# A change to a kernel

A Trainium2 kernel in Tile for eight cores. Each change is traced through the code before it is run; then its result is given, and at the end why.

## The inputs

From the reference program:

~~~python
D_MODEL = 2048
BATCH = 1
SEQ = 512
DEPTH = 1
HEAD_DIM = 128
D_MIX = D_MODEL
D_CONV = D_MIX // 4
D_FOX = (3 * D_MIX) // 8
D_NSA = D_MIX - D_CONV - D_FOX
H_FOX = D_FOX // HEAD_DIM
H_NSA = D_NSA // HEAD_DIM
NSA_KV_HEADS = 2
NSA_GROUP = H_NSA // NSA_KV_HEADS
NSA_KV_DIM = NSA_KV_HEADS * HEAD_DIM
CONV_WIDTH = 3
Q_BLOCK = 128
CMP_LEN = 32
CMP_STRIDE = 16
CMP_HIDDEN = 256
SEL_LEN = 64
SEL_TOPK = 16
WINDOW = 512
REL_BUCKETS = 32
REL_MAX_DIST = 128
NORM_EPS = 1e-6
NEG_BIG = -1e30
FORCED_SCORE = 1e4
N_IN = 4 * D_CONV + 4 * D_FOX + H_FOX + 2 * D_NSA + 6 * NSA_KV_DIM + 3 * H_NSA
kernel_name = "hybrid_conv_fox_nsa_trunk"
_drawn_inputs = setup_float32
def setup_float32(seed: int = 0) -> dict:
    key = jax.random.key(0)
    ks = jax.random.split(key, 18)
    f32 = jnp.float32
    def nrm(k, shape, sc):
        return jax.random.normal(k, shape, f32) * sc
    flat_cmp = CMP_LEN * HEAD_DIM
    return {
        'x': nrm(ks[0], (BATCH, SEQ, D_MODEL), 1.0),
        'c': nrm(ks[1], (BATCH, D_MODEL), 1.0),
        'w_ada': nrm(ks[2], (DEPTH, D_MODEL, 3 * D_MODEL), 0.5 * D_MODEL ** -0.5),
        'b_ada': nrm(ks[3], (DEPTH, 3 * D_MODEL), 0.02),
        'pre_norm': 1.0 + nrm(ks[4], (DEPTH, D_MODEL), 0.05),
        'post_norm': 1.0 + nrm(ks[5], (DEPTH, D_MODEL), 0.05),
        'w_in': nrm(ks[6], (DEPTH, D_MODEL, N_IN), D_MODEL ** -0.5),
        'b_forget': jax.random.uniform(ks[7], (DEPTH, H_FOX), f32, 1.0, 4.0),
        'conv_w': nrm(ks[8], (DEPTH, CONV_WIDTH, D_CONV), CONV_WIDTH ** -0.5),
        'cmp_pe_k': nrm(ks[9], (DEPTH, CMP_LEN, HEAD_DIM), 0.5),
        'cmp_w1_k': nrm(ks[10], (DEPTH, flat_cmp, CMP_HIDDEN), flat_cmp ** -0.5),
        'cmp_w2_k': nrm(ks[11], (DEPTH, CMP_HIDDEN, HEAD_DIM), 2.0 * CMP_HIDDEN ** -0.5),
        'cmp_pe_v': nrm(ks[12], (DEPTH, CMP_LEN, HEAD_DIM), 0.5),
        'cmp_w1_v': nrm(ks[13], (DEPTH, flat_cmp, CMP_HIDDEN), flat_cmp ** -0.5),
        'cmp_w2_v': nrm(ks[14], (DEPTH, CMP_HIDDEN, HEAD_DIM), 2.0 * CMP_HIDDEN ** -0.5),
        'w_out': nrm(ks[15], (DEPTH, D_MIX, D_MODEL), D_MIX ** -0.5),
        'rel_bias': nrm(ks[16], (REL_BUCKETS, H_NSA), 0.5),
    }
def setup_float32(seed=0):
    import zlib
    import numpy as np
    out = dict(_drawn_inputs(seed))
    spreads = {}
    factors = {'post_norm': 3.658, 'cmp_pe_k': 3.112}
    for name, (base, spread) in spreads.items():
        noise = np.random.default_rng([zlib.crc32(name.encode()), seed]).standard_normal(out[name].shape)
        drawn = base * np.exp(spread * noise) if base else spread * noise
        out[name] = __import__('jax').numpy.asarray(drawn.astype(out[name].dtype))
    for name, factor in factors.items():
        out[name] = (out[name] * factor).astype(out[name].dtype)
    return out
def setup_inputs():
    return {k: jnp.asarray(v).astype(jnp.bfloat16) for k, v in setup_float32(0).items()}
~~~

## The kernel

This version passes the check below. Parts that the changes do not touch are left out, as marked.

~~~python
import math
import numpy as np
import concourse.bass as bass
from concourse import mybir
from concourse.kernels.custom_comms.operand import DstId, remote_transfer
from concourse.libnrt import PhysicalAddress, get_dma_mask_from_physical, logical_to_physical_core_id
F32 = mybir.dt.float32
BF = mybir.dt.bfloat16
AF = mybir.ActivationFunctionType
OP = mybir.AluOpType
AX = mybir.AxisListType
GROUP = [list(range(8))]
NEG = -1.0e30
SCALE = 128 ** -0.5
def input_shard_spec():
    c8 = ("core_a", "core_b", "hbm")
    return {
        "x": (None, c8, None),
        "c": (None, c8),
        "w_ada": (None, c8, None),
        "w_out": (None, None, c8),
        "cmp_w1_k": (None, None, ("core_b", "hbm")),
        "cmp_w1_v": (None, None, ("core_b", "hbm")),
    }
def _bucket(n):
    n = np.maximum(n, 0)
    nf = np.maximum(n, 16).astype(np.float32)
    large = 16 + (np.log(nf / np.float32(16)).astype(np.float32) / np.float32(math.log(8.0))
                  * np.float32(16)).astype(np.int32)
    return np.where(n < 16, n, np.minimum(large, 31))
def _tables():
# ... lines 32 to 38 left out
    rev = np.eye(32)[::-1]
    def put(blocks):
        t = np.zeros((128, 128))
        for src, dst in blocks:
            t[32 * src:32 * src + 32, 32 * dst:32 * dst + 32] = rev
        return t
# ... lines 45 to 56 left out
    cy = put([(0, 0), (1, 1)])
    tabs = np.concatenate([t0, t1, t2, t3, ty0, ty5, cx, cy], axis=1)
    isv = np.array([[0, 0, 0], [0, 0, 0], [1, 1, 1], [1, 1, 1],
                    [0, 0, 0], [0, 0, 0], [1, 1, 0], [0, 1, 1]], np.float32)
    rows = np.arange(64)
    percore = np.zeros((8, 128, 7), np.float32)
    for r in range(8):
        q = np.where(rows < 32, 32 * r + rows, 256 + 32 * r + rows - 32)
        percore[r, 0:64, 3] = q >= 31
    percore[:, :, 0:3] = isv[:, None, :]
    percore[:, :, 4:7] = 1.0 - isv[:, None, :]
    return onehot.astype(bf), np.eye(128).astype(bf), tabs.astype(bf), percore
def kernel(tc, ins, outs):
    nc = tc.nc
    out = outs[0]
    x = ins["x"][0]
    w_in = ins["w_in"][0]
    w_ada = ins["w_ada"][0]
    onehot_d, ident_d, tabs_d, percore_d = [nc.inline_tensor(t, name=f"tab{i}") for i, t in enumerate(_tables())]
    def after(inst, other):
        tc.add_manual_dep(inst.ins, other.ins.name,
                          mybir.DependencyInfo(mybir.DependencyClass.Sync, mybir.DependencyReason.DATA),
                          reason="dma order")
        return inst
# ... lines 81 to 85 left out
    ):
        def ct(shape, dt, name, tag=None):
            return cp.tile(shape, dt, name=name, tag=tag or name)
        def mm(shape, dt, name):
            return pp.tile(shape, dt, name=name, tag="mm", bufs=3)
        def ps(shape, dt, name):
            return pp.tile(shape, dt, name=name, tag="s", bufs=3)
        def pt(shape, dt, name):
            return pp.tile(shape, dt, name=name, tag="pt", bufs=2)
# ... lines 95 to 102 left out
        qz = ct([128, 8, 192], BF, "qz")
        cv = ct([128, 8, 136], BF, "cv")
        yall = [ct([128, 16, 8, 32], BF, f"yall{i}") for i in range(2)]
        ssall = [ct([128, 9, 2], F32, f"ssall{i}") for i in range(2)]
        fin = [ct([128, 2, 8, 256], BF, f"fin{i}") for i in range(2)]
        dests = [modall, gateall, xr, xnT, wfg, kvall, fall, hidall, qz, cv, *yall, *ssall, *fin]
        w_v = w_in.rearrange("(k p) c -> p k c", p=128)
        wada_v = w_ada.rearrange("(k p) c -> p k c", p=128)
        with tc.collective(replica_groups=GROUP, shared_outs=[d[:] for d in dests], sems=28) as cc:
            sems = iter(cc.sems)
            def send(dst, src, pat, rearr=False):
                s = next(sems)
                kw = {"rearrange": pat} if rearr else {"repeat": pat}
                inc = cc.remote_dma_broadcast_einops(dst, src, remote_sem=s, **kw)
                cc.wait_inc(s, inc, acquire=[dst])
            xo = ct([64, 2048], BF, "xo")
            nc.sync.dma_start(out=xo[:], in_=x[:, :])
# ... lines 120 to 139 left out
            def load_kv(q):
                k0, k1 = cuts[q], cuts[q + 1]
                return nc.sync.dma_start(out=wkv[:, k0:k1, :], in_=w_v[:, k0:k1, bass.ds(off_kv, 384)])
# ... lines 143 to 150 left out
            def small_loads():
                nc.scalar.dma_start(out=small[0:48, :], in_=ins["b_ada"][0].rearrange("(r p) -> r p", p=128))
                nc.scalar.dma_start(out=small[48:64, :], in_=ins["pre_norm"][0].rearrange("(r p) -> r p", p=128))
                nc.scalar.dma_start(out=small[64:76, :], in_=ins["conv_w"][0].rearrange("j (k p) -> (j k) p", p=128))
                nc.scalar.dma_start(out=rel[0:32, 0:6], in_=ins["rel_bias"][:, :])
# ... lines 156 to 172 left out
            def ada_mm(t0, t1):
                for t in range(t0, t1):
                    for k in range(2):
                        nc.tensor.matmul(pmod[:, t:t + 1], wada[:, k, t * 128:(t + 1) * 128], cT[:, k:k + 1],
                                         start=t == 0 and k == 0, stop=k == 1, skip_group_check=True)
            pwarm = mm([128, 512], F32, "pwarm")
            def spin(n):
                for _ in range(n):
                    nc.tensor.matmul(pwarm[:], ident[:], wada[:, 0, 0:512], start=True, stop=True)
# ... lines 182 to 191 left out
            def send_x(q):
                k0, k1 = cuts[q], cuts[q + 1]
                send(xnT[:, k0:k1], xoT[:, k0:k1], "R p t f -> S p t R f")
# ... lines 195 to 215 left out
                pv = ps([7, 400], F32, "pv")
                nc.tensor.matmul(pv[:], rel[:], onehot[:, hf * 400:(hf + 1) * 400], start=True, stop=True)
                nc.scalar.copy(vb[:, hf * 400:(hf + 1) * 400], pv[:])
            vd = nc.dram_tensor("vd", [7, 800], BF)
# ... lines 220 to 222 left out
            wr = w_in.rearrange("(r j p) c -> r p j c", r=8, p=128)
            nc.sync.dma_start(out=wfgo[:, :, 0:6], in_=wr[bass.ds(pid, 1), :, :, 4352:4358].rearrange("o p j c -> (o p) j c"))
            nc.sync.dma_start(out=wfgo[:, :, 6:24], in_=wr[bass.ds(pid, 1), :, :, 7430:7448].rearrange("o p j c -> (o p) j c"))
            nc.sync.dma_start(out=vd[:, :], in_=vb[:])
            percore = ct([128, 7], F32, "percore")
            nc.sync.dma_start(out=percore[:], in_=percore_d[bass.ds(pid, 1), :, :].rearrange("o p c -> (o p) c"))
            wqz = ct([128, 16, 384], BF, "wqz")
            off_qz = pid * 384 + 2048 + ((pid + 2) // 4) * 1542 + ((pid + 2) // 8) * 12
            for q in range(2):
                nc.sync.dma_start(out=wqz[:, 8 * q:8 * q + 8, :], in_=w_v[:, 8 * q:8 * q + 8, bass.ds(off_qz, 384)])
            FX = ct([128, 768], BF, "FX")
            bx = ct([128, 2, 512], BF, "bx")
# ... lines 235 to 257 left out
            nc.gpsimd.memset(cvs[:, 0, :, 0, 0:2], 0.0)
            nc.gpsimd.memset(FX[0:96, :], 0.0)
            zero6 = ct([6, 512], F32, "zero6")
            nc.gpsimd.memset(zero6[:], 0.0)
            G = ct([128, 2, 5], F32, "G")
            nc.gpsimd.memset(G[:], 1.0)
            for i in range(2):
                nc.gpsimd.memset(ssall[i][:, 8], 1e-6)
            Gc = ct([128, 2, 2], F32, "Gc")
            nc.gpsimd.memset(Gc[:], 0.0)
            kcv = ct([128, 3, 512], BF, "kcv")
            nc.gpsimd.memset(kcv[:, 2, 32:512], 0.0)
            identf = ct([128, 128], F32, "identf")
            nc.gpsimd.tensor_copy(identf[:], ident[:])
            hT = xnT[:].rearrange("p k r f -> p k (r f)")
            kvs = ct([128, 3, 512], BF, "kvs", "t4")
            pk = [mm([128, 512], F32, f"pk{t}") for t in range(3)]
            def kv_mm(k, t):
                nc.tensor.matmul(pk[t][:], wkv[:, k, t * 128:(t + 1) * 128], hT[:, k], start=k == 0, stop=k == 15)
            for k in range(16):
                shift, scale = ash[:, k:k + 1], ash[:, 16 + k:17 + k]
# ... lines 279 to 296 left out
            kts = [wp.tile([128, 512], BF, name="kt", tag="kt", bufs=3) for _ in range(3)]
# ... lines 298 to 319 left out
            def kv_form(t):
                pn_ = pt([128, 512], BF, "pnat")
                for b in range(4):
                    nc.tensor.transpose(pn_[:, b * 128:(b + 1) * 128], kts[t][:, b * 128:(b + 1) * 128], ident[:])
                nc.vector.tensor_scalar(kts[t][:], kts[t][:], percore[:, 4 + t:5 + t], None, OP.mult)
                return nc.vector.scalar_tensor_tensor(kvs[:, t], pn_[:], percore[:, t:t + 1], kts[t][:], OP.mult, OP.add)
            def kv_send(t):
                send(kvall[:, :, t], kvs[:, t], "R p f -> S p R f")
            def qz_mm(pq, t, ks):
                for k in ks:
                    nc.tensor.matmul(pq[:], wqz[:, k, t * 128:(t + 1) * 128], hT[:, k], start=k == 0, stop=k == 15)
            def qz_evac(pq, t):
                v = pq[:].rearrange("p (a s f) -> p s a f", a=2, s=8)
                nc.scalar.copy(qzs[:, 0:4, t], v[:, 0:4])
                return nc.vector.tensor_copy(qzs[:, 4:8, t], v[:, 4:8])
            xc = ct([128, 4, 256], BF, "xc")
            pn = ct([128, 256], BF, "pn")
            wadag = ct([128, 2, 2048], BF, "wadag", "t5")
            pq = ps([128, 512], F32, "pq")
            qz_mm(pq, 0, range(0, 2))
# ... lines 340 to 386 left out
            for i in range(2):
                nc.scalar.copy(xc[64 * i:64 * i + 64], xr[:].rearrange("p (b i) f -> p i b f", i=2)[:, i])
            send(qz[:], qzs[:].rearrange("p s t a f -> p s (t a f)"), "R p S f -> S p R f", rearr=True)
            qzv = qz[:].rearrange("p r (t f) -> p (r t) f", t=3)
            after(nc.sync.dma_start(out=w1[:], in_=ins["cmp_w1_k"][0].rearrange("(l d) h -> d l h", d=128), cond=pid < 4), qz_i)
            nc.sync.dma_start(out=w1[:], in_=ins["cmp_w1_v"][0].rearrange("(l d) h -> d l h", d=128), cond=pid >= 4)
            nc.sync.dma_start(out=wadag[:], in_=wada_v[:, :, 4096:6144])
            nc.sync.dma_start(out=pn[:], in_=ins["post_norm"][:, bass.ds(pid * 256, 256)].to_broadcast([128, 256]))
            def conv_steps():
                for t in range(2):
                    pc = mm([128, 512], F32, "pc")
                    for k in range(16):
                        nc.tensor.matmul(pc[:], wcv[:, k, t * 128:(t + 1) * 128], hT[:, k], start=k == 0, stop=k == 15)
                        if k < 15:
                            yield
                    pcv = pc[:].rearrange("p (a s f) -> p a s f", a=2, s=8)
                    pcs = pc[:].rearrange("p (a s f) -> p s a f", a=2, s=8)
                    nc.scalar.copy(cvs[:, 0:4, t, :, 2:34], pcs[:, 0:4])
                    nc.vector.tensor_copy(cvs[:, 4:8, t, :, 2:34], pcs[:, 4:8])
                    nc.vector.tensor_copy(cvs[:, 1:8, t, 0, 0:2], pcv[:, 0, 0:7, 30:32])
                    nc.vector.tensor_copy(cvs[:, 1:8, t, 1, 0:2], pcv[:, 1, 0:7, 30:32])
                    nc.vector.tensor_copy(cvs[:, 0, t, 1, 0:2], pcv[:, 0, 7, 30:32])
                    yield
                send(cv[:], cvs[:].rearrange("p s t a f -> p s (t a f)"), "R p S f -> S p R f", rearr=True)
            conv_gen = conv_steps()
            def fill(gen, n):
                for _ in range(n):
                    next(gen, None)
            cvv = cv[:].rearrange("p r (t a f) -> p (r t) a f", t=2, a=2)
            qs = ct([128, 12, 64], BF, "qs")
            nc.vector.tensor_scalar(qs[:, 0:6], qzv[:, 0:6], SCALE, None, OP.mult)
            nc.vector.tensor_scalar(qs[:, 6:12], qzv[:, 12:18], SCALE, None, OP.mult)
            zt = ct([128, 12, 64], BF, "zt")
            sz = ct([128, 12, 64], BF, "sz")
            def z_silu(i):
                zin = qzv[:, 6 + 12 * i:12 + 12 * i]
                nc.scalar.activation(zt[:, 6 * i:6 * i + 6], zin, AF.Tanh, scale=0.5)
                nc.gpsimd.tensor_scalar(zt[:, 6 * i:6 * i + 6], zt[:, 6 * i:6 * i + 6], 0.5, 0.5, OP.mult, OP.add)
                nc.gpsimd.tensor_tensor(sz[:, 6 * i:6 * i + 6], zt[:, 6 * i:6 * i + 6], zin, OP.mult)
# ... lines 426 to 431 left out
            def fx(a, w):
                return FX[:, 512:512 + w] if a == 0 else FX[:, 0:w]
            def stage_scores(n):
                a, i = seq[n]
                w = 256 if a == 0 else 512
                us = units[4 * i:4 * i + 4]
                R = 32 * len(us)
                S = st[n]["S"] = ps([128, w], F32, "S")
                first = [[(0, fx(a, w))], [(1, fx(a, w)), (4, by[:, a, 0:w])], [(2, bx[:, a, 0:w])], [(3, bx[:, a, 0:w])], [(5, by[:, a, 0:w])]][i]
                for m, (tb, mv) in enumerate(first):
                    kk = 64 if tb >= 4 else 128
                    nc.tensor.matmul(S[0:R], tabs[0:kk, tb, 0:R], mv, start=m == 0, stop=False, skip_group_check=True)
                for j, (kind, h, br) in enumerate(us):
                    q, k = (qs[:, h], kv[:, h]) if kind == "f" else (qs[:, 6 + h], kv[:, 16 + 4 * br + h // 3])
                    nc.tensor.matmul(S[32 * j:32 * j + 32, :], q[:, 32 * a:32 * a + 32], k[:, 0:w], start=False, stop=True,
                                     tile_position=(0, 32 * j), skip_group_check=True)
            def rows_of(n):
                return 64 if seq[n][1] == 4 else 128
            def stage_max(n):
                R = rows_of(n)
                nm = st[n]["nm"] = wp.tile([128, 1], F32, name="nm", tag="nm", bufs=4)
                nc.vector.tensor_reduce(nm[0:R], st[n]["S"][0:R], AX.X, OP.max, negate=True)
            def stage_exp(n):
                a, i = seq[n]
                R = rows_of(n)
                w = 256 if a == 0 else 512
                P = st[n]["P"] = wp.tile([128, 512], BF, name="P", tag="P", bufs=3)
                sm = st[n]["sm"] = wp.tile([128, 1], F32, name="sm", tag="sm", bufs=4)
                nc.scalar.activation(P[0:R, 0:w], st[n]["S"][0:R], AF.Exp, bias=st[n]["nm"][0:R], accum_out=sm[0:R])
            def stage_norm(n):
                a, i = seq[n]
                R = rows_of(n)
                w = 256 if a == 0 else 512
                rc = wp.tile([128, 1], F32, name="rc", tag="rc", bufs=4)
                nc.vector.reciprocal(rc[0:R], st[n]["sm"][0:R])
                P = st[n]["P"]
                nc.vector.tensor_scalar(P[0:R, 0:w], P[0:R, 0:w], rc[0:R], G[0:R, a, i:i + 1], OP.mult, OP.mult)
            def stage_flip(n):
                a, i = seq[n]
                R = rows_of(n)
                nb = 2 if a == 0 else 4
                pT = pt([128, 4, 128], BF, "pT")
                P = st[n]["P"]
                for b in range(nb):
                    nc.tensor.transpose(pT[:, b, 0:R], P[0:R, b * 128:(b + 1) * 128], ident[0:R, 0:R])
                PT = st[n]["PT"] = wp.tile([128, 4, 128], BF, name="PT", tag="PT", bufs=3)
                if n % 3 == 2:
                    nc.vector.tensor_copy(PT[:, 0:nb, 0:R], pT[:, 0:nb, 0:R])
                else:
                    nc.scalar.copy(PT[:, 0:nb, 0:R], pT[:, 0:nb, 0:R])
            def pv_mm(a, dst, lhsT, rhs):
                nc.tensor.matmul(dst, lhsT, rhs, start=not po_open[a], stop=True, skip_group_check=True)
                po_open[a] = True
            def stage_pv(n):
                a, i = seq[n]
                nb = 2 if a == 0 else 4
                PT = st[n]["PT"]
                if po[a] is None:
                    po[a] = mm([128, 12, 32], F32, f"po{a}")
                us = units[4 * i:4 * i + 4]
                for b in range(nb):
                    if i in (2, 3):
                        h = us[0][1]
                        for br in range(2):
                            pv_mm(a, po[a][:, 6 + h:8 + h], kv[:, 18 + 4 * br + h // 3, b * 128:(b + 1) * 128],
                                  PT[:, b].rearrange("p (x y f) -> p y x f", x=2, y=2)[:, br])
                    else:
                        for j, (kind, h, br) in enumerate(us):
                            vt = 6 + h if kind == "f" else 18 + 4 * br + h // 3
                            pv_mm(a, po[a][:, h if kind == "f" else 6 + h], kv[:, vt, b * 128:(b + 1) * 128], PT[:, b, 32 * j:32 * j + 32])
            def pv_cmp(a):
                for (xx, j0, h, nh) in [(0, 0, 1, 2), (0, 2, 3, 2), (1, 0, 0, 1), (1, 1, 5, 1)]:
                    pv_mm(a, po[a][:, 6 + h:6 + h + nh], vc[:, h // 3], PTc[:, a, xx, 32 * j0:32 * j0 + 32 * nh])
            def y_mul(a, h0, h1):
                nc.vector.tensor_tensor(yT[:, a, 4 + h0:4 + h1], po[a][:, h0:h1], sz[:, h0:h1, 32 * a:32 * a + 32], OP.mult)
            def y_send(a, t0, t1):
                send(yall[a][:, t0:t1], yT[:, a, t0:t1], "R p t f -> S p t R f")
            py = [None, None]
            def out_steps(a, order):
                py[a] = mm([128, 2, 256], F32, f"py{a}")
                for i, t in enumerate(order):
                    for b in range(2):
                        nc.tensor.matmul(py[a][:, b], yall[a][:, t, 4 * b:4 * b + 4].rearrange("p r f -> p (r f)"), wo[:, t],
                                         start=i == 0 and b == 0, stop=i == 15, skip_group_check=True)
                    yield
            rst = [None, None]
            def post_a(a):
                ssl = ct([128, 2], F32, f"ssl{a}")
                yg = ct([128, 2, 256], F32, f"yg{a}", "cum" if a == 0 else "r1")
                jk = ct([128, 2, 256], BF, f"jk{a}")
                nc.scalar.activation(jk[:, 0], py[a][:, 0], AF.Square, scale=2048 ** -0.5, accum_out=ssl[:, 0:1])
                i = nc.scalar.activation(jk[:, 1], py[a][:, 1], AF.Square, scale=2048 ** -0.5, accum_out=ssl[:, 1:2])
                send(ssall[a][:, 0:8], ssl[:], "R p f -> S p R f")
                for b in range(2):
                    nc.vector.tensor_tensor(yg[:, b], py[a][:, b], gg[:], OP.mult)
                return yg, i
            def post_b(a, yg):
                sst = ct([128, 2], F32, f"sst{a}")
                nc.vector.tensor_reduce(sst[:], ssall[a][:].rearrange("p r b -> p b r"), AX.X, OP.add)
                r = ct([128, 2], F32, f"rst{a}")
                nc.gpsimd.tensor_tensor(r[:], sst[:], neghalf[:, 0:2], OP.pow)
                fo = ct([128, 2, 256], BF, f"fo{a}")
                for b in range(2):
                    nc.vector.scalar_tensor_tensor(fo[:, b], yg[:, b], r[:, b:b + 1], xc[:, 2 * a + b], OP.mult, OP.add)
                send_first(fin[a][:], fo[:])
                ov = out[0].rearrange("(b p) (r f) -> p b r f", p=128, r=8)
                for b in range(2):
                    nc.sync.dma_start(out=ov[:, 2 * a + b], in_=fin[a][:, b], cond=pid == 0)
            def send_first(dst, src):
                ss = [next(sems), next(sems)]
                for arm in tc.SwitchCoreId([mybir.EngineType.Pool]):
                    rank = arm.logical % 8
                    chip = [logical_to_physical_core_id(arm.logical - rank + r, arm.node_id_4, trn_type="TRN2") for r in range(8)]
                    pa = PhysicalAddress.from_phys(chip[0])
                    for b in range(2):
                        cc.remote_dma_fused([remote_transfer(
                            dst_ids=[DstId(rid=pa.rid, pnc=pa.pnc)], remote_sem=ss[b].sem, src=src[:, b], dst=dst[:, b, rank],
                            dma_engine_mask=get_dma_mask_from_physical(chip[rank], chip[0]))])
                    if rank == 0:
                        total = sum(get_dma_mask_from_physical(c, chip[0]).bit_count() for c in chip)
                        for b in range(2):
                            cc.wait_inc(ss[b], total, acquire=[dst[:, b]])
            def mlp():
                ph = pt([64, 3, 31], F32, "ph")
                for l in range(32):
                    nc.tensor.matmul(ph[:], w1[:, l], kcv[:, :, l:l + 481:16], start=l == 0, stop=l == 31)
                pb = ct([64, 2], F32, "pb")
                nc.vector.tensor_copy(pb[:, 0:1], ph[:, 2, 0:1])
                nc.vector.tensor_scalar(pb[:, 1:2], pb[:, 0:1], 0.5, None, OP.mult)
                hth = ct([64, 2, 31], F32, "hth")
                nc.scalar.activation(hth[:], ph[:, 0:2], AF.Tanh, bias=pb[:, 1:2], scale=0.5)
                hb = ct([64, 2, 31], F32, "hb")
                nc.vector.tensor_scalar(hb[:], ph[:, 0:2], pb[:, 0:1], None, OP.add)
                hid = ct([64, 62], BF, "hid")
                hid_i = nc.vector.scalar_tensor_tensor(hid[:].rearrange("p (g n) -> p g n", g=2), hth[:], 1.0, hb[:], OP.add, OP.mult)
                send(hidall[:], hid[:], "R p f -> S p R f")
                after(nc.sync.dma_start(out=wo, in_=ins["w_out"][0].rearrange("(k p) c -> p k c", p=128)), hid_i)
            kc = ct([128, 62], BF, "kc")
            vc = ct([31, 2, 128], BF, "vc")
            PTc = ct([31, 2, 2, 128], BF, "PTc")
            def cmp_kv():
                pkc = pt([128, 62], F32, "pkc")
                for r in range(4):
                    nc.tensor.matmul(pkc[:], w2[:, 0, r], hidall[:, r], start=r == 0, stop=r == 3)
                nc.vector.tensor_scalar(kc[:], pkc[:], 0.5, None, OP.mult)
                pvc = pt([31, 2, 128], F32, "pvc")
                for g in range(2):
                    for r in range(4):
                        nc.tensor.matmul(pvc[:, g], hidall[:, 4 + r, g * 31:g * 31 + 31], w2[:, 1, r], start=r == 0, stop=r == 3)
                nc.vector.tensor_scalar(vc[:], pvc[:], 0.5, None, OP.mult)
            def cmp_scores():
                Sc = pt([128, 2, 2, 31], F32, "Sc")
                for a in range(2):
                    nc.tensor.matmul(Sc[:, a, 0], tabs[:, 6], bx[:, a, 31:512:16], start=a == 0, stop=False, skip_group_check=True)
                    nc.tensor.matmul(Sc[:, a, 1], tabs[0:64, 7], by[:, a, 31:512:16], start=False, stop=False, skip_group_check=True)
                    for xx, j, h in [(0, 0, 1), (0, 1, 2), (0, 2, 3), (0, 3, 4), (1, 0, 0), (1, 1, 5)]:
                        nc.tensor.matmul(Sc[32 * j:32 * j + 32, a, xx], qs[:, 6 + h, 32 * a:32 * a + 32], kc[:, (h // 3) * 31:(h // 3) * 31 + 31],
                                         start=False, stop=True, tile_position=(0, 32 * j), skip_group_check=True)
                s4 = Sc[:].rearrange("p a x n -> p (a x) n")
                nmc = ct([128, 4], F32, "nmc")
                nc.vector.tensor_reduce(nmc[:], s4, AX.X, OP.max)
                Pd = ct([128, 4, 31], F32, "Pd")
                nc.vector.tensor_tensor(Pd[:], s4, nmc[:].unsqueeze(2).to_broadcast([128, 4, 31]), OP.subtract)
                nc.scalar.activation(Pd[:], Pd[:], AF.Exp)
                return Pd
            def cmp_norm(Pd):
                smc = ct([128, 4], F32, "smc")
                nc.vector.tensor_reduce(smc[:], Pd[:], AX.X, OP.add)
                nc.vector.reciprocal(smc[:], smc[:])
                nc.vector.tensor_tensor(smc[:], smc[:], Gc[:].rearrange("p a x -> p (a x)"), OP.mult)
                Pc = ct([128, 4, 31], BF, "Pc")
                nc.vector.tensor_tensor(Pc[:], Pd[:], smc[:].unsqueeze(2).to_broadcast([128, 4, 31]), OP.mult)
                return Pc
            def cmp_flip(Pc):
                pTc = pt([31, 4, 128], BF, "pTc")
                for t in range(4):
                    nc.tensor.transpose(pTc[:, t], Pc[:, t], ident[:])
                nc.scalar.copy(PTc[:].rearrange("p a x f -> p (a x) f"), pTc[:])
# ... lines 610 to 612 left out
            czt = ct([128, 4, 2, 32], F32, "czt")
            def conv_gate_t():
                nc.scalar.activation(czt[:], cvv[:, 12:16, :, 2:34], AF.Tanh, scale=0.5)
            def conv_gate_v():
                nc.vector.scalar_tensor_tensor(czt[:], czt[:], 1.0, cvv[:, 12:16, :, 2:34], OP.add, OP.mult)
                nc.vector.scalar_tensor_tensor(czt[:], czt[:], 0.5, cvv[:, 4:8, :, 2:34], OP.mult, OP.mult)
            def conv_gate(a):
                nc.gpsimd.tensor_tensor(cy[:, :, a], cvv[:, 8:12, a], cvv[:, 0:4, a], OP.mult)
                for j in range(3):
                    wj = cw[:, j, :].unsqueeze(2).to_broadcast([128, 4, 32])
                    dst = cz if j == 0 else cz2
                    nc.gpsimd.tensor_tensor(dst[:, :, a], cy[:, :, a, j:j + 32], wj, OP.mult)
                    if j:
                        nc.gpsimd.tensor_tensor(cz[:, :, a], cz[:, :, a], cz2[:, :, a], OP.add)
                nc.gpsimd.tensor_tensor(yT[:, a, 0:4], czt[:, :, a], cz[:, :, a], OP.mult)
            gg = ct([128, 256], F32, "gg")
            def gate_part():
                pgc = pt([128, 16], F32, "pgc")
                for t in range(16):
                    for k in range(2):
                        nc.tensor.matmul(pgc[:, t:t + 1], wadag[:, k, t * 128:(t + 1) * 128], cT[:, k:k + 1],
                                         start=t == 0 and k == 0, stop=k == 1, skip_group_check=True)
                gp = ct([128, 16], F32, "gp")
                nc.vector.tensor_tensor(gp[:], pgc[:], sc[:, 32:48], OP.add)
                send(gateall[:], gp[:], "R p f -> S p R f")
            def gate_row():
                gcol = ct([128, 2], F32, "gcol")
                nc.vector.tensor_reduce(gcol[:], gateall[:, :, bass.ds(pid_v * 2, 2)].rearrange("p r t -> p t r"), AX.X, OP.add)
                pgb = pt([128, 256], F32, "pgb")
                for i in range(2):
                    nc.tensor.matmul(pgb[:, 128 * i:128 * i + 128], gcol[:, i:i + 1].to_broadcast([128, 128]), identf[:],
                                     start=i == 0, stop=True, skip_group_check=True)
                nc.vector.tensor_tensor(gg[:], pgb[:], pn[:], OP.mult)
            def step(n, f1=0, f2=0, gen=None, pv=True):
                if n < 10:
                    stage_scores(n)
                    stage_max(n)
                if 0 <= n - 2 < 10:
                    stage_flip(n - 2)
                if gen:
                    fill(gen, f1)
                if n < 10:
                    stage_exp(n)
                if 0 <= n - 1 < 10:
                    stage_norm(n - 1)
                if pv and 0 <= n - 3 < 10:
                    stage_pv(n - 3)
                if gen:
                    fill(gen, f2)
            fill(conv_gen, 11)
            step(0, 2, 1, conv_gen)
            step(1, 2, 1, conv_gen)
            z_silu(0)
            step(2, 2, 1, conv_gen)
            mlp()
            step(3, 2, 1, conv_gen)
            z_silu(1)
            step(4, 2, 1, conv_gen)
            y_mul(0, 0, 4)
            gate_part()
            step(5, 2, 2, conv_gen)
            y_mul(0, 4, 6)
            y_send(0, 4, 10)
            cmp_kv()
            fill(conv_gen, 5)
            conv_gate_t()
            step(6)
            Pd = cmp_scores()
            conv_gate_v()
            conv_gate(0)
            step(7)
            Pc = cmp_norm(Pd)
            out_a = out_steps(0, list(range(4, 10)) + list(range(10, 16)) + list(range(4)))
            fill(out_a, 4)
            cmp_flip(Pc)
            y_send(0, 0, 4)
            step(8, 2, 0, out_a)
            y_mul(1, 0, 4)
            pv_cmp(0)
            y_mul(0, 6, 12)
            y_send(0, 10, 16)
            conv_gate(1)
            step(9)
            y_mul(1, 4, 6)
            pv_cmp(1)
            y_mul(1, 6, 7)
            y_send(1, 4, 11)
            y_send(1, 0, 4)
            gate_row()
            fill(out_a, 6)
            step(10)
            y_mul(1, 7, 9)
            fill(out_a, 16)
            ygA, _ = post_a(0)
            out_b = out_steps(1, list(range(4, 11)) + list(range(4)) + list(range(11, 16)))
            step(11)
            y_mul(1, 9, 11)
            y_send(1, 11, 15)
            fill(out_b, 5)
            step(12, 0, 0)
            y_mul(1, 11, 12)
            y_send(1, 15, 16)
            post_b(0, ygA)
            fill(out_b, 17)
            ygB, _ = post_a(1)
            post_b(1, ygB)
~~~

## The check

Each version is built for the chip and then run in the instruction-level simulator with its race detector on. The run must end, and the outputs must be finite and agree with the reference within bounds. A version can fail by a data race, a semaphore race, a deadlock, NaN or inf, wrong values, a read of memory that it has not written, or a refusal by the build. The simulator fills memory that was never written with NaN and refuses most reads of bytes that still belong to an earlier tile. Tile gives a tile its slot at its first write; tiles of one tag take their slots in the order in which the code first writes them, while other ready work may be reordered; a deadlock over slots is found when the kernel is built. The race detector takes semaphore waits and drains, with what follows from them, as order. Queue order serves between TensorE's matmuls and transposes, except in the row-tile case below; on another engine it does not order a compute instruction's write after an earlier compute instruction's read, whatever the distance. It also counts as data races, when nothing orders them, two engines on one PSUM bank and 32-partition quadrant, reads included; two matmuls from different row tiles of one tiling mode into one bank and quadrant; and two Pool instructions in which different Q7 cores both read or both write the same 16 partitions, the cores being counted from each operand's start partition. A wait on an engine's compute instruction covers its earlier compute instructions. Most reads of SBUF or PSUM bytes last written under another tensor's name are refused, padding included.

## Change 1, to the kernel above

~~~diff
--- before.py
+++ after.py
@@ -59,12 +59,13 @@
     isv = np.array([[0, 0, 0], [0, 0, 0], [1, 1, 1], [1, 1, 1],
                     [0, 0, 0], [0, 0, 0], [1, 1, 0], [0, 1, 1]], np.float32)
     rows = np.arange(64)
-    percore = np.zeros((8, 128, 7), np.float32)
+    percore = np.zeros((8, 128, 8), np.float32)
     for r in range(8):
         q = np.where(rows < 32, 32 * r + rows, 256 + 32 * r + rows - 32)
         percore[r, 0:64, 3] = q >= 31
     percore[:, :, 0:3] = isv[:, None, :]
     percore[:, :, 4:7] = 1.0 - isv[:, None, :]
+    percore[:, :, 7] = np.where(np.isin(np.arange(8), (0, 1, 4, 5)), SCALE, 1.0)[:, None]
     return onehot.astype(bf), np.eye(128).astype(bf), tabs.astype(bf), percore
 def kernel(tc, ins, outs):
     nc = tc.nc
@@ -103,7 +104,7 @@
         qz = ct([128, 8, 192], BF, "qz")
         cv = ct([128, 8, 136], BF, "cv")
         yall = [ct([128, 16, 8, 32], BF, f"yall{i}") for i in range(2)]
-        ssall = [ct([128, 9, 2], F32, f"ssall{i}") for i in range(2)]
+        ssall = [ct([128, 9, 2], F32, "ssall0")] + [ct([128, 9], F32, f"ssall{i}") for i in (1, 2)]
         fin = [ct([128, 2, 8, 256], BF, f"fin{i}") for i in range(2)]
         dests = [modall, gateall, xr, xnT, wfg, kvall, fall, hidall, qz, cv, *yall, *ssall, *fin]
         w_v = w_in.rearrange("(k p) c -> p k c", p=128)
@@ -224,7 +225,7 @@
             nc.sync.dma_start(out=wfgo[:, :, 0:6], in_=wr[bass.ds(pid, 1), :, :, 4352:4358].rearrange("o p j c -> (o p) j c"))
             nc.sync.dma_start(out=wfgo[:, :, 6:24], in_=wr[bass.ds(pid, 1), :, :, 7430:7448].rearrange("o p j c -> (o p) j c"))
             nc.sync.dma_start(out=vd[:, :], in_=vb[:])
-            percore = ct([128, 7], F32, "percore")
+            percore = ct([128, 8], F32, "percore")
             nc.sync.dma_start(out=percore[:], in_=percore_d[bass.ds(pid, 1), :, :].rearrange("o p c -> (o p) c"))
             wqz = ct([128, 16, 384], BF, "wqz")
             off_qz = pid * 384 + 2048 + ((pid + 2) // 4) * 1542 + ((pid + 2) // 8) * 12
@@ -261,14 +262,12 @@
             nc.gpsimd.memset(zero6[:], 0.0)
             G = ct([128, 2, 5], F32, "G")
             nc.gpsimd.memset(G[:], 1.0)
-            for i in range(2):
-                nc.gpsimd.memset(ssall[i][:, 8], 1e-6)
+            for i in range(3):
+                nc.gpsimd.memset(ssall[i][:, 8:9], 1e-6)
             Gc = ct([128, 2, 2], F32, "Gc")
             nc.gpsimd.memset(Gc[:], 0.0)
             kcv = ct([128, 3, 512], BF, "kcv")
             nc.gpsimd.memset(kcv[:, 2, 32:512], 0.0)
-            identf = ct([128, 128], F32, "identf")
-            nc.gpsimd.tensor_copy(identf[:], ident[:])
             hT = xnT[:].rearrange("p k r f -> p k (r f)")
             kvs = ct([128, 3, 512], BF, "kvs", "t4")
             pk = [mm([128, 512], F32, f"pk{t}") for t in range(3)]
@@ -330,8 +329,8 @@
                     nc.tensor.matmul(pq[:], wqz[:, k, t * 128:(t + 1) * 128], hT[:, k], start=k == 0, stop=k == 15)
             def qz_evac(pq, t):
                 v = pq[:].rearrange("p (a s f) -> p s a f", a=2, s=8)
-                nc.scalar.copy(qzs[:, 0:4, t], v[:, 0:4])
-                return nc.vector.tensor_copy(qzs[:, 4:8, t], v[:, 4:8])
+                nc.scalar.activation(qzs[:, 0:4, t], v[:, 0:4], AF.Copy, scale=percore[:, 7:8])
+                return nc.vector.tensor_scalar(qzs[:, 4:8, t], v[:, 4:8], percore[:, 7:8], None, OP.mult)
             xc = ct([128, 4, 256], BF, "xc")
             pn = ct([128, 256], BF, "pn")
             wadag = ct([128, 2, 2048], BF, "wadag", "t5")
@@ -390,7 +389,7 @@
             qzv = qz[:].rearrange("p r (t f) -> p (r t) f", t=3)
             after(nc.sync.dma_start(out=w1[:], in_=ins["cmp_w1_k"][0].rearrange("(l d) h -> d l h", d=128), cond=pid < 4), qz_i)
             nc.sync.dma_start(out=w1[:], in_=ins["cmp_w1_v"][0].rearrange("(l d) h -> d l h", d=128), cond=pid >= 4)
-            nc.sync.dma_start(out=wadag[:], in_=wada_v[:, :, 4096:6144])
+            nc.sync.dma_start(out=wo, in_=ins["w_out"][0].rearrange("(k p) c -> p k c", p=128))
             nc.sync.dma_start(out=pn[:], in_=ins["post_norm"][:, bass.ds(pid * 256, 256)].to_broadcast([128, 256]))
             def conv_steps():
                 for t in range(2):
@@ -413,9 +412,6 @@
                 for _ in range(n):
                     next(gen, None)
             cvv = cv[:].rearrange("p r (t a f) -> p (r t) a f", t=2, a=2)
-            qs = ct([128, 12, 64], BF, "qs")
-            nc.vector.tensor_scalar(qs[:, 0:6], qzv[:, 0:6], SCALE, None, OP.mult)
-            nc.vector.tensor_scalar(qs[:, 6:12], qzv[:, 12:18], SCALE, None, OP.mult)
             zt = ct([128, 12, 64], BF, "zt")
             sz = ct([128, 12, 64], BF, "sz")
             def z_silu(i):
@@ -442,7 +438,7 @@
                     kk = 64 if tb >= 4 else 128
                     nc.tensor.matmul(S[0:R], tabs[0:kk, tb, 0:R], mv, start=m == 0, stop=False, skip_group_check=True)
                 for j, (kind, h, br) in enumerate(us):
-                    q, k = (qs[:, h], kv[:, h]) if kind == "f" else (qs[:, 6 + h], kv[:, 16 + 4 * br + h // 3])
+                    q, k = (qzv[:, h], kv[:, h]) if kind == "f" else (qzv[:, 12 + h], kv[:, 16 + 4 * br + h // 3])
                     nc.tensor.matmul(S[32 * j:32 * j + 32, :], q[:, 32 * a:32 * a + 32], k[:, 0:w], start=False, stop=True,
                                      tile_position=(0, 32 * j), skip_group_check=True)
             def rows_of(n):
@@ -475,10 +471,7 @@
                 for b in range(nb):
                     nc.tensor.transpose(pT[:, b, 0:R], P[0:R, b * 128:(b + 1) * 128], ident[0:R, 0:R])
                 PT = st[n]["PT"] = wp.tile([128, 4, 128], BF, name="PT", tag="PT", bufs=3)
-                if n % 3 == 2:
-                    nc.vector.tensor_copy(PT[:, 0:nb, 0:R], pT[:, 0:nb, 0:R])
-                else:
-                    nc.scalar.copy(PT[:, 0:nb, 0:R], pT[:, 0:nb, 0:R])
+                nc.scalar.copy(PT[:, 0:nb, 0:R], pT[:, 0:nb, 0:R])
             def pv_mm(a, dst, lhsT, rhs):
                 nc.tensor.matmul(dst, lhsT, rhs, start=not po_open[a], stop=True, skip_group_check=True)
                 po_open[a] = True
@@ -509,48 +502,75 @@
             py = [None, None]
             def out_steps(a, order):
                 py[a] = mm([128, 2, 256], F32, f"py{a}")
-                for i, t in enumerate(order):
+                def one(i, t, b):
+                    nc.tensor.matmul(py[a][:, b], yall[a][:, t, 4 * b:4 * b + 4].rearrange("p r f -> p (r f)"), wo[:, t],
+                                     start=i == 0 and b == 0, stop=i == 15, skip_group_check=True)
+                if a == 0:
+                    for i, t in enumerate(order):
+                        for b in range(2):
+                            one(i, t, b)
+                        yield
+                else:
                     for b in range(2):
-                        nc.tensor.matmul(py[a][:, b], yall[a][:, t, 4 * b:4 * b + 4].rearrange("p r f -> p (r f)"), wo[:, t],
-                                         start=i == 0 and b == 0, stop=i == 15, skip_group_check=True)
-                    yield
-            rst = [None, None]
-            def post_a(a):
-                ssl = ct([128, 2], F32, f"ssl{a}")
-                yg = ct([128, 2, 256], F32, f"yg{a}", "cum" if a == 0 else "r1")
-                jk = ct([128, 2, 256], BF, f"jk{a}")
-                nc.scalar.activation(jk[:, 0], py[a][:, 0], AF.Square, scale=2048 ** -0.5, accum_out=ssl[:, 0:1])
-                i = nc.scalar.activation(jk[:, 1], py[a][:, 1], AF.Square, scale=2048 ** -0.5, accum_out=ssl[:, 1:2])
-                send(ssall[a][:, 0:8], ssl[:], "R p f -> S p R f")
-                for b in range(2):
-                    nc.vector.tensor_tensor(yg[:, b], py[a][:, b], gg[:], OP.mult)
-                return yg, i
-            def post_b(a, yg):
-                sst = ct([128, 2], F32, f"sst{a}")
-                nc.vector.tensor_reduce(sst[:], ssall[a][:].rearrange("p r b -> p b r"), AX.X, OP.add)
-                r = ct([128, 2], F32, f"rst{a}")
-                nc.gpsimd.tensor_tensor(r[:], sst[:], neghalf[:, 0:2], OP.pow)
-                fo = ct([128, 2, 256], BF, f"fo{a}")
-                for b in range(2):
-                    nc.vector.scalar_tensor_tensor(fo[:, b], yg[:, b], r[:, b:b + 1], xc[:, 2 * a + b], OP.mult, OP.add)
-                send_first(fin[a][:], fo[:])
-                ov = out[0].rearrange("(b p) (r f) -> p b r f", p=128, r=8)
-                for b in range(2):
-                    nc.sync.dma_start(out=ov[:, 2 * a + b], in_=fin[a][:, b], cond=pid == 0)
-            def send_first(dst, src):
-                ss = [next(sems), next(sems)]
+                        for i, t in enumerate(order):
+                            one(i, t, b)
+                            if i % 2:
+                                yield
+            yg = [ct([128, 2, 256], F32, "yg0", "cum"), ct([128, 2, 256], F32, "yg1", "r1")]
+            jk = ct([128, 4, 256], BF, "jk")
+            ssl = [ct([128, 2], F32, "sslA")] + [ct([128, 1], F32, f"ssl{i}") for i in (1, 2)]
+            sst = ct([128, 4], F32, "sst")
+            rst = [ct([128, 2], F32, "rst0")] + [ct([128, 1], F32, f"rst{i}") for i in (1, 2)]
+            fo = [[ct([128, 256], BF, f"fo{a}{b}") for b in range(2)] for a in range(2)]
+            ov = out[0].rearrange("(b p) (r f) -> p b r f", p=128, r=8)
+            def square(a, b, dst):
+                nc.scalar.activation(jk[:, 2 * a + b], py[a][:, b], AF.Square, scale=2048 ** -0.5, accum_out=dst)
+            def gate_y(a, b):
+                nc.vector.tensor_tensor(yg[a][:, b], py[a][:, b], gg[:], OP.mult)
+            def finish(a, b, r):
+                nc.vector.scalar_tensor_tensor(fo[a][b][:], yg[a][:, b], r, xc[:, 2 * a + b], OP.mult, OP.add)
+            def store(a, b):
+                nc.sync.dma_start(out=ov[:, 2 * a + b], in_=fin[a][:, b], cond=pid == 0)
+            def send_first(*blocks):
+                ss = [next(sems) for _ in blocks]
                 for arm in tc.SwitchCoreId([mybir.EngineType.Pool]):
                     rank = arm.logical % 8
                     chip = [logical_to_physical_core_id(arm.logical - rank + r, arm.node_id_4, trn_type="TRN2") for r in range(8)]
                     pa = PhysicalAddress.from_phys(chip[0])
-                    for b in range(2):
+                    for s, (a, b) in zip(ss, blocks):
                         cc.remote_dma_fused([remote_transfer(
-                            dst_ids=[DstId(rid=pa.rid, pnc=pa.pnc)], remote_sem=ss[b].sem, src=src[:, b], dst=dst[:, b, rank],
+                            dst_ids=[DstId(rid=pa.rid, pnc=pa.pnc)], remote_sem=s.sem, src=fo[a][b][:], dst=fin[a][:, b, rank],
                             dma_engine_mask=get_dma_mask_from_physical(chip[rank], chip[0]))])
                     if rank == 0:
                         total = sum(get_dma_mask_from_physical(c, chip[0]).bit_count() for c in chip)
-                        for b in range(2):
-                            cc.wait_inc(ss[b], total, acquire=[dst[:, b]])
+                        for s, (a, b) in zip(ss, blocks):
+                            cc.wait_inc(s, total, acquire=[fin[a][:, b]])
+            def post_a0():
+                for b in range(2):
+                    square(0, b, ssl[0][:, b:b + 1])
+                send(ssall[0][:, 0:8], ssl[0][:], "R p f -> S p R f")
+                for b in range(2):
+                    gate_y(0, b)
+            def post_b0():
+                nc.vector.tensor_reduce(sst[:, 0:2], ssall[0][:].rearrange("p r b -> p b r"), AX.X, OP.add)
+                nc.gpsimd.tensor_tensor(rst[0][:], sst[:, 0:2], neghalf[:, 0:2], OP.pow)
+            def post_c0():
+                for b in range(2):
+                    finish(0, b, rst[0][:, b:b + 1])
+                send_first((0, 0), (0, 1))
+                store(0, 0)
+                store(0, 1)
+            def post_a1(b):
+                square(1, b, ssl[1 + b][:])
+                send(ssall[1 + b][:, 0:8], ssl[1 + b][:], "R p f -> S p (R f)")
+                gate_y(1, b)
+            def post_b1(b):
+                nc.vector.tensor_reduce(sst[:, 2 + b:3 + b], ssall[1 + b][:], AX.X, OP.add)
+                nc.gpsimd.tensor_tensor(rst[1 + b][:], sst[:, 2 + b:3 + b], neghalf[:, 0:1], OP.pow)
+            def post_c1(b):
+                finish(1, b, rst[1 + b][:])
+                send_first((1, b))
+                store(1, b)
             def mlp():
                 ph = pt([64, 3, 31], F32, "ph")
                 for l in range(32):
@@ -565,7 +585,7 @@
                 hid = ct([64, 62], BF, "hid")
                 hid_i = nc.vector.scalar_tensor_tensor(hid[:].rearrange("p (g n) -> p g n", g=2), hth[:], 1.0, hb[:], OP.add, OP.mult)
                 send(hidall[:], hid[:], "R p f -> S p R f")
-                after(nc.sync.dma_start(out=wo, in_=ins["w_out"][0].rearrange("(k p) c -> p k c", p=128)), hid_i)
+                after(nc.sync.dma_start(out=wadag[:], in_=wada_v[:, :, 4096:6144]), hid_i)
             kc = ct([128, 62], BF, "kc")
             vc = ct([31, 2, 128], BF, "vc")
             PTc = ct([31, 2, 2, 128], BF, "PTc")
@@ -585,7 +605,7 @@
                     nc.tensor.matmul(Sc[:, a, 0], tabs[:, 6], bx[:, a, 31:512:16], start=a == 0, stop=False, skip_group_check=True)
                     nc.tensor.matmul(Sc[:, a, 1], tabs[0:64, 7], by[:, a, 31:512:16], start=False, stop=False, skip_group_check=True)
                     for xx, j, h in [(0, 0, 1), (0, 1, 2), (0, 2, 3), (0, 3, 4), (1, 0, 0), (1, 1, 5)]:
-                        nc.tensor.matmul(Sc[32 * j:32 * j + 32, a, xx], qs[:, 6 + h, 32 * a:32 * a + 32], kc[:, (h // 3) * 31:(h // 3) * 31 + 31],
+                        nc.tensor.matmul(Sc[32 * j:32 * j + 32, a, xx], qzv[:, 12 + h, 32 * a:32 * a + 32], kc[:, (h // 3) * 31:(h // 3) * 31 + 31],
                                          start=False, stop=True, tile_position=(0, 32 * j), skip_group_check=True)
                 s4 = Sc[:].rearrange("p a x n -> p (a x) n")
                 nmc = ct([128, 4], F32, "nmc")
@@ -626,6 +646,7 @@
                         nc.gpsimd.tensor_tensor(cz[:, :, a], cz[:, :, a], cz2[:, :, a], OP.add)
                 nc.gpsimd.tensor_tensor(yT[:, a, 0:4], czt[:, :, a], cz[:, :, a], OP.mult)
             gg = ct([128, 256], F32, "gg")
+            gd = nc.dram_tensor("gd", [2, 128], F32)
             def gate_part():
                 pgc = pt([128, 16], F32, "pgc")
                 for t in range(16):
@@ -638,81 +659,113 @@
             def gate_row():
                 gcol = ct([128, 2], F32, "gcol")
                 nc.vector.tensor_reduce(gcol[:], gateall[:, :, bass.ds(pid_v * 2, 2)].rearrange("p r t -> p t r"), AX.X, OP.add)
-                pgb = pt([128, 256], F32, "pgb")
-                for i in range(2):
-                    nc.tensor.matmul(pgb[:, 128 * i:128 * i + 128], gcol[:, i:i + 1].to_broadcast([128, 128]), identf[:],
-                                     start=i == 0, stop=True, skip_group_check=True)
-                nc.vector.tensor_tensor(gg[:], pgb[:], pn[:], OP.mult)
-            def step(n, f1=0, f2=0, gen=None, pv=True):
-                if n < 10:
-                    stage_scores(n)
-                    stage_max(n)
-                if 0 <= n - 2 < 10:
-                    stage_flip(n - 2)
-                if gen:
-                    fill(gen, f1)
-                if n < 10:
-                    stage_exp(n)
-                if 0 <= n - 1 < 10:
-                    stage_norm(n - 1)
-                if pv and 0 <= n - 3 < 10:
-                    stage_pv(n - 3)
-                if gen:
-                    fill(gen, f2)
-            fill(conv_gen, 11)
-            step(0, 2, 1, conv_gen)
-            step(1, 2, 1, conv_gen)
+                nc.sync.dma_start(out=gd.rearrange("t p -> p t"), in_=gcol[:])
+                nc.sync.dma_start(out=gg[:], in_=gd.rearrange("t p -> (t p)").unsqueeze(0).to_broadcast([128, 256]))
+            def gate_norm():
+                nc.gpsimd.tensor_tensor(gg[:], gg[:], pn[:], OP.mult)
+            def fc(n):
+                fill(conv_gen, n)
+            def sm(n):
+                stage_scores(n)
+                stage_max(n)
+            fc(11)
             z_silu(0)
-            step(2, 2, 1, conv_gen)
+            sm(0)
+            stage_exp(0)
+            fc(3)
+            sm(1)
+            stage_norm(0)
+            fc(3)
+            stage_exp(1)
+            sm(2)
+            stage_flip(0)
+            stage_norm(1)
+            fc(3)
+            stage_exp(2)
+            stage_flip(1)
+            stage_pv(0)
+            sm(3)
+            stage_norm(2)
             mlp()
-            step(3, 2, 1, conv_gen)
+            stage_exp(3)
+            stage_flip(2)
+            stage_pv(1)
+            sm(4)
+            stage_norm(3)
+            y_mul(0, 0, 6)
+            y_send(0, 4, 10)
             z_silu(1)
-            step(4, 2, 1, conv_gen)
-            y_mul(0, 0, 4)
+            fc(3)
+            stage_exp(4)
+            stage_flip(3)
+            stage_pv(2)
+            sm(5)
+            stage_norm(4)
+            fc(3)
+            stage_exp(5)
+            stage_flip(4)
+            stage_pv(3)
+            sm(6)
+            stage_norm(5)
+            fc(6)
+            conv_gate_t()
+            stage_exp(6)
+            stage_pv(4)
+            cmp_kv()
+            stage_flip(5)
+            sm(7)
+            Pd = cmp_scores()
+            stage_norm(6)
+            stage_pv(5)
+            stage_exp(7)
+            stage_flip(6)
+            Pc = cmp_norm(Pd)
             gate_part()
-            step(5, 2, 2, conv_gen)
-            y_mul(0, 4, 6)
-            y_send(0, 4, 10)
-            cmp_kv()
-            fill(conv_gen, 5)
-            conv_gate_t()
-            step(6)
-            Pd = cmp_scores()
+            sm(8)
+            stage_norm(7)
+            stage_pv(6)
+            cmp_flip(Pc)
+            stage_exp(8)
+            y_mul(1, 0, 6)
+            y_send(1, 4, 10)
             conv_gate_v()
-            conv_gate(0)
-            step(7)
-            Pc = cmp_norm(Pd)
-            out_a = out_steps(0, list(range(4, 10)) + list(range(10, 16)) + list(range(4)))
-            fill(out_a, 4)
-            cmp_flip(Pc)
-            y_send(0, 0, 4)
-            step(8, 2, 0, out_a)
-            y_mul(1, 0, 4)
+            stage_flip(7)
             pv_cmp(0)
             y_mul(0, 6, 12)
             y_send(0, 10, 16)
+            conv_gate(0)
+            sm(9)
+            stage_norm(8)
+            stage_pv(7)
+            pv_cmp(1)
+            stage_exp(9)
+            y_send(0, 0, 4)
             conv_gate(1)
-            step(9)
-            y_mul(1, 4, 6)
-            pv_cmp(1)
-            y_mul(1, 6, 7)
-            y_send(1, 4, 11)
+            gate_row()
+            out_a = out_steps(0, list(range(4, 16)) + list(range(4)))
+            fill(out_a, 2)
+            stage_flip(8)
+            fill(out_a, 4)
+            stage_norm(9)
+            stage_pv(8)
+            fill(out_a, 2)
+            stage_flip(9)
+            fill(out_a, 4)
+            stage_pv(9)
+            y_mul(1, 6, 12)
+            y_send(1, 10, 16)
             y_send(1, 0, 4)
-            gate_row()
-            fill(out_a, 6)
-            step(10)
-            y_mul(1, 7, 9)
-            fill(out_a, 16)
-            ygA, _ = post_a(0)
-            out_b = out_steps(1, list(range(4, 11)) + list(range(4)) + list(range(11, 16)))
-            step(11)
-            y_mul(1, 9, 11)
-            y_send(1, 11, 15)
-            fill(out_b, 5)
-            step(12, 0, 0)
-            y_mul(1, 11, 12)
-            y_send(1, 15, 16)
-            post_b(0, ygA)
-            fill(out_b, 17)
-            ygB, _ = post_a(1)
-            post_b(1, ygB)
+            gate_norm()
+            fill(out_a, 17)
+            post_a0()
+            out_b = out_steps(1, list(range(4, 10)) + list(range(4)) + list(range(10, 16)))
+            fill(out_b, 8)
+            post_b0()
+            post_a1(0)
+            post_c0()
+            fill(out_b, 9)
+            post_a1(1)
+            post_b1(0)
+            post_c1(0)
+            post_b1(1)
+            post_c1(1)
~~~

### Trace

1. The hunks in order.
- `percore` grows from 7 to 8 columns; column 7 is SCALE on cores 0, 1, 4, 5 and 1.0 elsewhere.
- `ssall` becomes three tiles: [128, 9, 2] and two of [128, 9]. The memset covers column 8 of each.
- `identf` is removed.
- `qz_evac` scales by `percore[:, 7:8]` on ScalarE and VectorE. `qs` goes, and the scores read `qzv`.
- The loads of `wo` and `wadag` swap places.
- `stage_flip` always evacuates `pT` on ScalarE.
- `out_steps(1)` runs b outermost, and the tail is split per block (`jk`, `ssl`, `sst`, `rst`, `fo`, `send_first`).
- `gate_row` goes through DRAM `gd`; `gate_norm` is on Pool.
- `step` is replaced by a hand-written schedule, with `fc(n)` advancing `conv_gen`.

2. Is the scale on the right heads? Each core owns 3 of 24 head tiles. Cores 0 and 1 hold 0..5, cores 4 and 5 hold 12..17. Those are the ranges that `qs` took, `qzv[:, 0:6]` and `qzv[:, 12:18]`. The z tiles 6..11 and 18..23 get 1.0. Head h of the second kind is now `qzv[:, 12 + h]`, h up to 5, so 17 at most. Indices agree. The scale is an fp32 [128, 1] operand in SBUF, filled by the `percore` DMA, and the Trainium skill's ScalarE page lists per-partition pointer scales. Legal as far as printed.

3. Do the semaphores suffice (`sems=28`)? Old schedule: 7 `y_send`, 2 sums, 4 in `send_first`, 13 in all. New: 6 `y_send`, 3 sums, 2+1+1 in `send_first`, again 13. The count does not grow.

4. Does `out_steps(1)` lose sums in its bank? `py1` is [128, 2, 256] F32, 2048 bytes, one bank. For b=0 the yields fall at i=1, 3, ..., 15, which is 8, so `fill(out_b, 8)` finishes b=0 before `post_a1(0)` reads it. The start at i=0, b=0 clears the bits of the whole bank; b=1 begins with start False on columns 256..511, whose bits are clear, so it overwrites and then adds. `fill(out_b, 9)` covers its 8 yields and the end. The reads of block 0 against matmuls of block 1 share a bank, which Tile serializes within a tensor. Sums survive.

5. Who writes `gd` before it is read? The first DMA stores `gcol` as [128, 2] through "t p -> p t", and the second reads all 256 values broadcast. `vd` is also a DRAM tensor whose write returns to no name, so no later `after` can have named it; its order comes from Tile, and `gd` is of the same kind. `gg` is then multiplied in place on Pool with `pn`, both in SBUF. `gate_norm` precedes the first `gate_y`. Bytes are present.

6. Does moving `wo` overwrite something still read? Its definition is left out. Readers after the new place and before the old one include `wcv` and `hT`, but those were also read after the old place, since the conv steps were unfinished at `mlp()`. An alias with them would already have broken the kernel. No printed line shows a conflict.

7. Do the y sends have their data? `seq` is left out. The old schedule reads heads 0..3 after `stage_pv(1)` and heads 4, 5 after `stage_pv(2)`; the new one reads 0..5 after `stage_pv(1)`, which is right if the order is a=0 groups 0, 1, 2 and so on. Nothing printed contradicts that, but it stays open. For a=1, heads 0..5 follow `stage_pv(6)` and heads 6..11 follow `stage_pv(9)` and `pv_cmp(1)`. The gate half `yT[:, a, 0:4]` is written by `conv_gate(a)` before its send.

8. Does `conv_gen` reach its send? The generator does, per t, 16 matmuls with `if k < 15: yield`, which is 15 yields, then the copies and one more `yield`. That is 16 per t and 32 in all. After the t loop stands `send(cv[:], cvs[:]...)`, outside it. The n-th `next` runs up to the n-th yield, so the first call stops after k=0 of t=0, the 16th after the evacuation of t=0, and the 32nd after the evacuation of t=1. The send needs a 33rd `next`.

9. How many calls does the old schedule make? `fill(conv_gen, 11)`, then steps 0..4 with 2+1 each, 15, making 26; step 5 with 2+2 makes 30; `fill(conv_gen, 5)` makes 35. The 33rd call sends and the last two meet the default None.

10. How many does the new one make? `fc(11)` gives 11. After `stage_exp(0)`: 14. After `stage_norm(0)`: 17. After `stage_norm(1)`: 20. After `z_silu(1)`: 23. After `stage_norm(4)`: 26. After `stage_norm(5)` `fc(6)`: 32. Is there a later `fc` or `fill(conv_gen`? All later fills name `out_a` or `out_b`. The total is 32, one short, so the send of `cv` is never emitted. `fill` does not exhaust the generator and nothing raises in Python.

11. What reads `cv`? `conv_gate_t()` follows directly and takes `cvv[:, 12:16, :, 2:34]`, then `conv_gate_v` and `conv_gate` take `cvv[:, 4:8]`, `cvv[:, 8:12]` and `cvv[:, 0:4]`. `cvv` is a view of `cv`, [128, 8, 136]. Its only writer printed is that send; the memsets fill `cvs`, the source. So 16 head tiles of `cv` are read on every core without any write, and the results go through `yT[:, a, 0:4]` into `yall` and the output.

12. Other new operands: `ssl[1 + b]` is [128, 1] and its pattern "S p (R f)" gives [128, 8], matching `ssall[1 + b][:, 0:8]`; `jk` indices 0..3 fit; `sst[:, 2 + b:3 + b]` stays within 4 columns. They close on shape.

13. Weighing. The missing 33rd `next` is certain on every schedule, while the open point on `seq` is only possible. The first consumer is the tanh in `conv_gate_t`, reading bytes of `cv` that nothing wrote. Those bytes hold NaN in the simulator, so NaN in the output is the alternative label; the cause is a read of unwritten memory, and that is the forecast.

Verdict before the run: it reads memory that it has not written, or goes out of bounds (chance of passing: 4 in 100).

### Result

The version read memory that it had not written, or went out of bounds.

~~~text
concourse.bass_interp.WorkerFailure: Worker process crashed during simulation: 1 (exit code 1), 2 (exit code 1), 3 (exit code 1), 4 (exit code 1), 5 (exit code 1), 6 (exit code 1), 7 (exit code 1), 8 (exit code 1)
Worker 1 raised RuntimeError: Attempt to read data for sbuf tensor cv_114 (id: 15) accessed memory that's uninitialized
(The other workers' errors are in this exception's `raised`, and on stderr.)
~~~

## Trying a fix

Steps 8 to 11 found it: `cv_114` in worker 1's message is the tile `cv`. `fc` makes 32 calls, the send needs a 33rd, and `conv_gate_t` reads through `cvv`. The repair supplies that call in the last `fc`; the `out_a` and `out_b` fills suffice.

~~~diff
--- before.py
+++ after.py
@@ -708,5 +708,5 @@
             sm(6)
             stage_norm(5)
-            fc(6)
+            fc(7)
             conv_gate_t()
             stage_exp(6)
~~~

The 33rd call follows the last copies into `cvs` and emits the send before `conv_gate_t` is written, so the tanh and the gates wait for the exchange. It takes one item of `sems`, as before the change, and adds no tile. Whatever comes after the crash is untested: the `gd` round trip, the reads of `wo` and the split tail. Group order 0 to 4 fits the old y_mul calls. Passing is likely. Chance of passing: 82 in 100.

The patched version passed the check.

The run confirms that the 33rd call suffices in the simulator; the patched version was not run on a chip. The patch cures the fault: the missing send is now traced, and nothing of the change is given up. An `fc(1)` directly before `conv_gate_t()` would do the same. That the group order fits the old `y_mul` calls is a reading of the left-out `seq`, which this pass supports but no run tested alone.

## Why change 1 failed

By generator semantics, code after the last yield runs only on one more `next`; until then neither the send of `cv` nor its `cc.wait_inc(s, inc, acquire=[dst])` is traced, and a later read has nothing to wait for. Before the change `fill(conv_gen, 5)` had two calls to spare. By the code a chip would be harmed too: the convolution part of `yT` would be computed from whatever bytes `cv` held (not run).

The trace in hindsight. The forecast was right. Steps 8 to 11 decided it, and their counts hold. Step 7 rested on the left-out `seq` and step 6 on the left-out definition of `wo`; step 5 inferred the ordering of `gd` from `vd`. The patched version passed the check with only the `fc` count changed, which suggests that these doubts were no faults in the simulator; it settles nothing about a chip. The trace named no second fault.

To carry over. When a schedule that advances a generator is rewritten by hand, add up the `next` calls before the first consumer of what the generator writes. They must reach the yield that follows the code the consumer needs, or be at least one more than all the yields if that code stands after the last yield.
